# A change to a kernel

A Trainium2 kernel in raw Bass. Each change is traced through the code before it is run; then its result is given, and at the end why.

## The inputs

From the reference program:

~~~python
D_MODEL = 1024
BATCH = 1
SEQ = 1024
DEPTH = 1
POOL_WINDOWS = (2, 4, 8, 16)
POOL_GROUP = D_MODEL // 8
POOL_WIDTH = POOL_GROUP * len(POOL_WINDOWS)
N_HEADS = 8
HEAD_DIM = 64
ATTN_WIDTH = N_HEADS * HEAD_DIM
KV_LATENT = 128
IDX_HEADS = 8
IDX_DIM = 64
TOPK_MAX = 256
Q_BLOCK = 128
D_FF = 4 * D_MODEL
NUM_BUCKETS = 32
MAX_DISTANCE = 128
MAX_EXACT = NUM_BUCKETS // 2
ALPHA = (2 * DEPTH) ** 0.25
BETA = (8 * DEPTH) ** -0.25
LN_EPS = 1e-5
MIX_WIDTH = POOL_WIDTH + ATTN_WIDTH
SPLIT_SIZES = (POOL_WIDTH, ATTN_WIDTH, KV_LATENT, IDX_HEADS * IDX_DIM, IDX_DIM, IDX_HEADS)
D_IN = sum(SPLIT_SIZES)
SPLIT_POINTS = tuple(int(v) for v in np.cumsum(SPLIT_SIZES)[:-1])
kernel_name = "hymba_pool_dsa_deepnorm_trunk"
_drawn_inputs = setup_inputs
def setup_inputs(seed: int = 0) -> dict:
    key = jax.random.key(seed)
    ks = jax.random.split(key, 20)
    def nrm(k, shape, scale):
        return jax.random.normal(k, shape, jnp.float32) * scale
    L = DEPTH
    return {
        "x": nrm(ks[0], (BATCH, SEQ, D_MODEL), 1.0),
        "emb_ln_g": 1.0 + nrm(ks[1], (D_MODEL,), 0.02),
        "emb_ln_b": nrm(ks[2], (D_MODEL,), 0.02),
        "rel_bias": nrm(ks[3], (NUM_BUCKETS, N_HEADS), 0.5),
        "w_in": nrm(ks[4], (L, D_MODEL, D_IN), D_MODEL ** -0.5),
        "pool_w": nrm(ks[5], (L, len(POOL_WINDOWS), POOL_GROUP, POOL_GROUP), POOL_GROUP ** -0.5),
        "pool_scale": 1.0 + nrm(ks[6], (L, POOL_WIDTH), 0.02),
        "kv_norm_g": 1.0 + nrm(ks[7], (L, KV_LATENT), 0.02),
        "w_uk": nrm(ks[8], (L, KV_LATENT, N_HEADS, HEAD_DIM), KV_LATENT ** -0.5),
        "w_uv": nrm(ks[9], (L, KV_LATENT, N_HEADS, HEAD_DIM), KV_LATENT ** -0.5 * BETA),
        "w_o": nrm(ks[10], (L, MIX_WIDTH, D_MODEL), MIX_WIDTH ** -0.5 * BETA),
        "ln1_g": 1.0 + nrm(ks[11], (L, D_MODEL), 0.02),
        "ln1_b": nrm(ks[12], (L, D_MODEL), 0.02),
        "w_up": nrm(ks[13], (L, D_MODEL, D_FF), D_MODEL ** -0.5),
        "w_down": nrm(ks[14], (L, D_FF, D_MODEL), D_FF ** -0.5 * BETA),
        "ln2_g": 1.0 + nrm(ks[15], (L, D_MODEL), 0.02),
        "ln2_b": nrm(ks[16], (L, D_MODEL), 0.02),
    }
def setup_inputs(seed=0):
    import zlib
    import numpy as np
    out = dict(_drawn_inputs(seed))
    spreads = {}
    factors = {'emb_ln_b': 2.691,
     'rel_bias': 6.246,
     'pool_scale': 8.0,
     'kv_norm_g': 8.0,
     'ln1_g': 2.713,
     'ln1_b': 2.799,
     'ln2_g': 2.853,
     'ln2_b': 2.857}
    for name, (base, spread) in spreads.items():
        noise = np.random.default_rng([zlib.crc32(name.encode()), seed]).standard_normal(out[name].shape)
        drawn = base * np.exp(spread * noise) if base else spread * noise
        out[name] = __import__('jax').numpy.asarray(drawn.astype(out[name].dtype))
    for name, factor in factors.items():
        out[name] = (out[name] * factor).astype(out[name].dtype)
    return out
~~~

## The kernel

This version passes the check below. Parts that the changes do not touch are left out, as marked.

~~~python
from contextlib import ExitStack
import numpy as np
import concourse.bass as bass
from concourse import mybir
F32 = mybir.dt.float32
F32R = mybir.dt.float32r
ALU = mybir.AluOpType
ACT = mybir.ActivationFunctionType
P = 128
S = 1024
D = 1024
KT = D // P
CHUNK = 512
CB = CHUNK // P
NB = S // P
HEADS = 8
HD = 64
# ... lines 18 to 28 left out
NEAR = 2 * P
FWIN = NEAR + P
# ... lines 31 to 45 left out
    return hot
def chunk_uses(c):
# ... lines 48 to 54 stand in the diff
        out = []
        for step in range(32 * c, 32 * c + 32 + 5):
            out += attention_step(c, step)
        return out
    names = ["vecs"] + [("xT", 0, k) for k in range(KT)] + chunk_uses(0)
    names += [("near", n) for n in range(4)] + [("ql", 0, h) for h in range(HEADS)]
# ... lines 61 to 67 stand in the diff
    return names
def block_head(m):
    c, r = divmod(m, 32)
    pair, r = divmod(r, 2 * HEADS)
    return CB * c + 2 * pair + r % 2, r // 2
def attention_step(c, step):
    lo, hi = 32 * c, 32 * c + 32
    out = []
    if step % 2 == 1 and lo <= step - 3 < hi:
        out += [("pv", (step - 3) // 2)]
    if step < hi:
        out += [("tr", step, t) for t in range((block_head(step)[0] + 4) // 4)]
    if step % 4 == 2 and lo <= step - 6 < hi:
# ... lines 81 to 86 stand in the diff
    G = {name: k for k, name in enumerate(uses)}
    TR = {name: n + 1 for n, name in enumerate(name for name in uses if name[0] == "tr")}
    VALUES = {name: n + 1 for n, name in enumerate(name for name in uses if name[0] == "vv")}
    EV = {name: sum(1 for n in uses[:k + 1] if n[0] not in ("proj", "rT", "pv")) for name, k in G.items()}
# ... lines 91 to 97 left out
    with ExitStack() as ctx:
# ... lines 99 to 104 left out
        def bank(name):
            if name[0] == "x1T" and name[2] == 1:
                return g_bank[(G[name] - name[3] + 2 + name[3] % 2) % 4]
            return g_bank[G[name] % 4]
        arena_at = -(-nc.sbuf_base // 32) * 32
        sb("arena", [P, (arena_at - nc.sbuf_base + int(116.25 * KB)) // 4])
        def part(name, kb, shape, dt=F32):
            return nc.alloc_sbuf_tensor_at(name, shape, dt, offset=arena_at + int(kb * KB))
# ... lines 113 to 122 left out
        near_up = part("near_up", 32, [P, HEADS, NEAR])
        wuk_raw = part("wuk_raw", 32, [P, HEADS * HD])
        hots = part("hots", 34, [NBUCKET, FWIN])
        bias_row = part("bias_row", 35.5, [HEADS, FWIN])
# ... lines 127 to 141 left out
        gains = part("gains", 104.25, [P, 2, D])
        latT = part("latT", 112.25, [P, S])
        v_part = [part(f"v_part{n}", kb, [P, D], F32R) for n, kb in enumerate((72, 76, 104.25, 108.25, 112.25))]
# ... lines 145 to 154 left out
        lat_val = part("lat_val", 78.25, [P, CB, LAT])
        val = part("val", 80.25, [P, 2, CHUNK])
# ... lines 157 to 162 stand in the diff
        emb_rows_g = part("emb_rows_g", 88.25, [P, 2, D])
        emb_stage = part("emb_stage", 96.25, [P, 2, D])
        rows = sb("rows", [P, CB, D])
# ... lines 166 to 173 left out
        wuv_hi = sb("wuv_hi", [P, HEADS * HD], F32R)
        wuv_lo = sb("wuv_lo", [P, HEADS * HD], F32R)
# ... lines 176 to 189 left out
        csum = sb("csum", [P, NB])
        crstd = sb("crstd", [P, NB])
        top8 = sb("top8", [P, 2, 8])
        neg_max = sb("neg_max", [P, 2])
        exp_sum = sb("exp_sum", [P, 2, 4])
        exp_rec = sb("exp_rec", [P, 2, 4])
# ... lines 196 to 203 stand in the diff
        def other_half(v):
            return other0[:, v // 2 % 2, :] if v < 16 else qT[:, 0, v // 2 % 2 * 2 * P:v // 2 % 2 * 2 * P + 2 * P]
# ... lines 206 to 216 left out
        x_in = [sem(f"x_in{b}") for b in range(NB)]
# ... lines 218 to 222 left out
        rows_in = sem("rows_in")
        spilled = sem("spilled")
        bias_out = sem("bias_out")
        bias_in = sem("bias_in")
        stored = sem("stored")
        g_full = sem("g_full")
        g_evac = sem("g_evac")
        bias_row_ready = sem("bias_row_ready")
# ... lines 231 to 239 left out
        xhat_ready = sem("xhat_ready")
        proj_full = sem("proj_full")
        emb_rows = sem("emb_rows")
# ... lines 243 to 250 left out
        iq_lo_ready = sem("iq_lo_ready")
# ... lines 252 to 265 left out
        wuv_lo_ready = sem("wuv_lo_ready")
        v_lo_ready = sem("v_lo_ready")
        cells_zero = sem("cells_zero")
        pv_full = sem("pv_full")
# ... lines 270 to 275 left out
        latT_hi_ready = sem("latT_hi_ready")
# ... lines 277 to 293 left out
        wo_added = sem("wo_added")
        y_added = sem("y_added")
# ... lines 296 to 302 stand in the diff
        U = {name: n for n, name in enumerate(units)}
        dve_lo = [n for n in units if n in (("ik", 0), ("c", 0), ("iq", 0, 0), ("iq", 0, 1), ("iq", 0, 2), ("iq", 0, 3))
                  or n[:2] == ("mlp", 1) or n[:3] == ("wo", 1, 1)]
        pool_lo = [n for n in units if n not in dve_lo]
        LO = {name: (lo_dve, n + 1) for n, name in enumerate(dve_lo)}
        LO.update({name: (lo_pool, n + 1) for n, name in enumerate(pool_lo)})
# ... lines 309 to 324 left out
        def wait_unit_done(eng, c, g, j, past=0):
            if j < GT:
                eng.wait_ge(g_full, g * GT + (past * GT + EV[("mlp", c, 0)] + j))
# ... lines 328 to 333 left out
        def wait_product(eng, name):
            if name[0] == "mlp":
                wait_unit_done(eng, name[1], name[2] // GUNITS, name[2] % GUNITS)
            elif name[0] != "wo":
                eng.wait_ge(g_full, EV[name])
# ... lines 339 to 342 left out
        def split_lo(eng, name, sem_lo, at=None):
            n = U[name]
            eng.wait_ge(hi_ready, n + 1 if at is None else at)
            eng.tensor_tensor(parts_of(name, lo_tile(name)), parts_of(name, wring[n % 4]),
                              parts_of(name, hi_tile(name)).bitcast(F32), ALU.subtract).then_inc(sem_lo, 1)
# ... lines 348 to 352 left out
        def _(sp):
# ... lines 354 to 396 left out
            def load_stage(b):
                sp.wait_ge(spilled, 16 * (NB + max(b - 1, 0)))
                sp.dma_start(emb_stage[:, b % 2, :], spilld[CB + b]).then_inc(stage_in, 16)
            def store_stage(b):
                sp.wait_ge(emb_rows, CB + b + 1)
                sp.dma_start(spilld[CB + b], emb_stage[:, b % 2, :]).then_inc(spilled, 16)
            def load_mlp_unit(c, g, j):
                first = U[("mlp", c, 0)]
                sem_lo, lo_base = LO[("mlp", c, 0)]
# ... lines 406 to 415 left out
            def store(b):
                sp.wait_ge(out_rows, b + 1)
                sp.dma_start(outd[b], rows[:, b, :]).then_inc(stored, 16)
            def load_units(names):
                for name in names:
                    load_unit(name)
            for b in range(CB):
                sp.dma_start(rows[:, b, :], xd[b]).then_inc(x_in[b], 16)
# ... lines 424 to 428 left out
            load_unit(units[1])
            load_unit(units[2])
            load_unit(units[3])
            sp.dma_start(wuk_raw[:, :], w_uk.rearrange("o c h d -> (o c) (h d)")).then_inc(late_in, 16)
            sp.dma_start(relb[:, :], rel_bias).then_inc(late_in, 16)
            sp.dma_start(hots[:, :], buckets).then_inc(late_in, 16)
# ... lines 435 to 455 stand in the diff
            sp.wait_ge(spilled, 16 * NB)
            sp.wait_ge(g_full, EV[("xT", 1, KT - 1)])
# ... lines 458 to 464 stand in the diff
            load_units(units[U[("wo", 1, 0, 0)]:U[("wo", 1, 1, 0)]])
            sp.wait_ge(spilled, 16 * (NB + CB))
            sp.wait_ge(masked, 64)
            for b in range(CB):
                sp.dma_start(score[:, b, :], spilld[CB + b]).then_inc(rows_in, 16)
            sp.wait_ge(pv_full, 32)
# ... lines 471 to 473 left out
            for n, (b, at) in enumerate(LAST_ROWS):
                sp.wait_ge(out_rows, CB + n + 1)
                sp.dma_start(outd[CB + b][:, at], score[:, b, at]).then_inc(stored, 16)
            sp.wait_ge(stored, 16 * (NB + 1))
        def pooling(eng, c, link):
            for g, w in enumerate(WINDOWS):
                u = uT[:, g % 2, :]
                eng.wait_ge(g_evac, EV[("u", c, g)])
# ... lines 482 to 491 left out
                if g >= 2:
                    eng.wait_ge(g_full, EV[("po", c, g - 2)])
# ... lines 494 to 497 left out
                at = w - 1 if c == 0 else 0
# ... lines 499 to 502 left out
        def x_lo(eng, what, c, sem_lo, affine=None):
            for k in range(KT):
                if affine and k % 2:
                    gain, bias = affine
                    eng.wait_ge(g_evac, EV[(what, c, k)])
                    eng.tensor_scalar(val[:, k % 2, :], bank((what, c, k))[:, :], gain[:, k:k + 1], bias[:, k:k + 1],
                                      ALU.mult, ALU.add).then_inc(val_ready, 1)
                    eng.wait_ge(val_ready, (0 if what == "xT" else 4 + 4 * c) + k // 2 + 1)
                eng.wait_ge(g_evac, EV[(what, c, k)])
                eng.tensor_tensor(xlo[:, k, :], val[:, k % 2, :], xhi[:, k, :].bitcast(F32), ALU.subtract).then_inc(sem_lo, 1)
# ... lines 513 to 532 left out
        def keys_queries_lo(eng, c, link, between=None):
            eng.wait_ge(g_evac, EV[("ik", c)])
            at = slice(c * CHUNK, (c + 1) * CHUNK)
# ... lines 536 to 549 left out
        def mlp_lo(eng, c, g, last, before=None):
# ... lines 551 to 563 left out
        def _(pool):
# ... lines 565 to 578 left out
            for i in range(2):
                pool.memset(score[:, i, 0:CHUNK], 0.0).then_inc(const_steps, 1)
# ... lines 581 to 586 left out
            def link(ins):
                steps[0] += 1
                ins.then_inc(pool_steps, 1)
                pool.wait_ge(pool_steps, steps[0])
            def inverse_std(l, blocks=range(CB)):
                eps = EPS / ALPHA ** 2 if l in (LN2_0, LN2_1) else EPS
                for b in blocks:
                    n = 4 * l + b
                    pool.wait_ge(stats_ready, n + 1)
                    pool.tensor_scalar(rstd[:, n:n + 1], mean_var[:, n, 1:2], eps, None, ALU.add).then_inc(var_eps, 1)
                    pool.wait_ge(var_eps, n + 1)
                    pool.tensor_tensor(rstd[:, n:n + 1], rstd[:, n:n + 1], power[:, :], ALU.pow).then_inc(rstd_ready, 1)
            def latents_inverse_rms(c):
                at = slice(CB * c, CB * c + CB)
                pool.wait_ge(csum_ready, CB * c + CB)
                link(pool.tensor_scalar(crstd[:, at], csum[:, at], 1.0 / LAT, EPS, ALU.mult, ALU.add))
                pool.tensor_tensor(crstd[:, at], crstd[:, at], power[:, :].to_broadcast([P, CB]), ALU.pow)\
                    .then_inc(crstd_ready, 1)
# ... lines 605 to 610 left out
            def spread_reciprocals(w):
                if w >= 2:
                    pool.wait_ge(rec_full, w - 1)
                if w == 8:
                    pool.wait_ge(g_evac, EV[("ql", 1, 3)])
                pool.wait_ge(rec_ready, w + 1)
                pool.tensor_copy(rec_rows(w).rearrange("p (e h d) -> p e h d", e=2, h=2),
# ... lines 618 to 624 stand in the diff
                            pool.memset(pair_slot(tiles, 16 * c + v)[:, k, 0, :].bitcast(F32), 0.0).then_inc(cells_zero, 1)
                for m in range(32 * c, 32 * c + 32):
                    i, h = block_head(m)
                    length = (i + 1) * P
                    near = min(NEAR, length)
# ... lines 630 to 633 left out
                    if h == 0 and length > NEAR:
                        pool.tensor_copy(mask[:, m % 2, 0:length - NEAR], score[:, i % CB, 0:length - NEAR])
                    pool.tensor_tensor(mask[:, m % 2, length - near:length], score[:, i % CB, length - near:length],
                                       near_bias[:, h, NEAR - near:NEAR], ALU.add).then_inc(mask_full, 1)
# ... lines 638 to 651 stand in the diff
                row = emb_stage[:, b % 2, :]
                link(pool.tensor_tensor(row, row, emb_rows_g[:, 0, :], ALU.mult))
                pool.tensor_tensor(row, row, emb_rows_g[:, 1, :], ALU.add).then_inc(emb_rows, 1)
            def add_y(c, g, nh):
                pool.wait_ge(g_full, EV[("x1T", c, 1, KT // 2 - 1)])
                for b in range(CB):
                    pool.wait_ge(y_evac, g * 8 + (8 * GROUPS * c + 4 * nh + b + 1 + CB))
                    piece = rows_of(c)[:, b, nh * 512:nh * 512 + 512]
                    pool.tensor_tensor(piece, piece, y_stage[:, b, :], ALU.add).then_inc(y_added, 1)
            def lo(*names):
# ... lines 662 to 671 stand in the diff
            lo(("q", 0, 3))
            inverse_std(EMB1, [2, 3])
            diagonals((2, 3))
            lo(("ik", 1), ("c", 1))
            x_lo(pool, "xT", 1, x_lo_pool)
            lo(("iq", 1, 0), ("iq", 1, 1))
            def ahead(p):
                if p == 1:
                    latents_inverse_rms(1)
                unit = units[U[("iq", 1, p)] + 2]
                lo(unit)
# ... lines 683 to 692 stand in the diff
            inverse_std(LN1_0)
            def add_at(c, g):
# ... lines 695 to 717 left out
        def _(dve):
# ... lines 719 to 727 left out
            def normalize(l, c):
                for b in range(CB + 1):
# ... lines 730 to 732 left out
                    if b > 0:
                        n = 4 * l + b - 1
                        dve.wait_ge(rstd_ready, n + 1)
                        nc.vector.tensor_scalar(rows[:, b - 1, :], rows[:, b - 1, :], mean_var[:, n, 0:1], rstd[:, n:n + 1],
                                                ALU.subtract, ALU.mult).then_inc(xhat_ready, 1)
# ... lines 738 to 770 left out
            def select_pair():
# ... lines 772 to 787 left out
                nc.vector.tensor_scalar(s, w[0], TAKEN, NEG, ALU.is_equal, ALU.mult).then_inc(mask_ready, 1)
# ... lines 789 to 814 left out
            def mask_logits(m):
# ... lines 816 to 819 left out
                if m >= 2:
                    i2 = block_head(m - 2)[0]
                    dve.wait_ge(g_full, EV[("tr", m - 2, (i2 + 4) // 4 - 1)])
# ... lines 823 to 825 left out
            def probabilities_lo(m):
                i = block_head(m)[0]
                for t in range((i + 4) // 4):
                    name = ("tr", m, t)
                    n = min(4, i + 1 - 4 * t)
                    at = slice(4 * t, 4 * t + n)
                    dve.wait_ge(g_evac, EV[name])
                    nc.vector.tensor_tensor(pair_slot(probs_lo, m // 2)[:, at, m % 2, :],
                                            bank(name)[:, 0:n * P].rearrange("p (k q) -> p k q", k=n),
                                            pair_slot(probs_hi, m // 2)[:, at, m % 2, :].bitcast(F32),
# ... lines 836 to 843 stand in the diff
                dve.wait_ge(g_evac, EV[name])
                nc.vector.scalar_tensor_tensor(out=qlat_lo[:, h, :], in0=bank(name)[:, :], scalar=HD ** -0.5,
                                               in1=qlat_hi[:, h, :].bitcast(F32), op0=ALU.mult, op1=ALU.subtract)\
                    .then_inc(qlat_lo_ready, 1)
# ... lines 848 to 854 stand in the diff
                name = ("pv", v)
                main, other = halves(v)
                dve.wait_ge(pv_full, v + 1)
                nc.vector.tensor_copy(other_half(v)[main, :], bank(name)[other, 0:2 * P]).then_inc(pv_other, 1)
                dve.wait_ge(pv_other, v + 1)
                nc.vector.tensor_tensor(att_outT[main, v // 2 % 4, pair_tokens(v)], bank(name)[main, 0:2 * P], other_half(v)[main, :],
                                        ALU.add).then_inc(folded, 1)
# ... lines 862 to 864 left out
            def scale_heads(w):
# ... lines 866 to 868 left out
                nc.vector.tensor_tensor(a, a, bank(("rT", w))[:, 0:2 * P], ALU.mult).then_inc(heads_normed, 1)
            def attention(c):
# ... lines 871 to 879 stand in the diff
                        fold((step - 4) // 2)
                    if step % 4 == 1 and 32 * c <= step - 5 < 32 * c + 32:
                        reciprocals((step - 5) // 4)
                    if step % 4 == 3 and 32 * c <= step - 7 < 32 * c + 32:
                        scale_heads((step - 7) // 4)
                    if step == 32 * c + 34:
                        mix_lo(c, 0)
            def mix_lo(c, n):
                raw, hi_part, lo_part = ((pool_out[c], pool_hi, pool_lo_part), (att_outT, att_hi, att_lo))[n]
# ... lines 889 to 892 left out
            def x1_norm(c, l, b):
# ... lines 894 to 897 left out
                chain(nc.vector.scalar_tensor_tensor(out=y, in0=y, scalar=mean_var[:, n, 0:1], in1=gains[:, 0, :],
                                                     op0=ALU.subtract, op1=ALU.mult))
                dve.wait_ge(rstd_ready, n + 1)
                nc.vector.scalar_tensor_tensor(out=y, in0=y, scalar=rstd[:, n:n + 1], in1=gains[:, 1, :],
# ... lines 902 to 908 stand in the diff
                        dve.wait_ge(proj_full, n + 1)
                        piece = rows_of(c)[:, b, nh * 512:nh * 512 + 512]
                        nc.vector.scalar_tensor_tensor(out=piece, in0=piece, scalar=ALPHA, in1=bank(("proj", c, nh, b))[:, :],
                                                       op0=ALU.mult, op1=ALU.add).then_inc(wo_added, 1)
# ... lines 913 to 947 left out
            def add_last(nh, b):
                piece = score[:, b, nh * 512:nh * 512 + 512]
                nc.vector.scalar_tensor_tensor(out=piece, in0=wide[b // 2][:, (b % 2) * 512:(b % 2) * 512 + 512],
                                               scalar=1.0 / ALPHA, in1=piece, op0=ALU.mult, op1=ALU.add).then_inc(y_evac, 1)
# ... lines 952 to 954 left out
            for step in normalize(EMB0, 0):
                pass
            split_lo(dve, ("ik", 0), lo_dve)
            x_lo(dve, "xT", 0, x_lo_dve, (emb_g, emb_b))
# ... lines 959 to 964 stand in the diff
                if n < 4:
# ... lines 966 to 978 stand in the diff
            for d in range(32, 48):
                add_score(d)
            for i in range(CB, NB):
                select(i)
            latents_lo(1)
# ... lines 984 to 1002 left out
        def _(act):
            def full(name):
                act.wait_ge(g_full, EV[name])
            def copy_out(name, out_ap, in_ap, func=ACT.Copy, **kw):
                full(name)
                nc.scalar.activation(out_ap, in_ap, func, **kw).then_inc(g_evac, 1)
            def transposed(c, what, g, b, sem_lo, lo_before):
                for k in range(KT):
# ... lines 1011 to 1014 left out
                    elif c == 1:
                        act.wait_ge(iq_lo_ready, 4)
# ... lines 1017 to 1019 left out
                    nc.scalar.activation(xhi[:, k, :], bank(name)[:, :], ACT.Identity, **affine).then_inc(g_evac, 1)
            def hi(name):
# ... lines 1022 to 1033 left out
                nc.scalar.activation(parts_of(name, hi_tile(name)), parts_of(name, wring[n % 4]), ACT.Copy).then_inc(hi_ready, 1)
# ... lines 1035 to 1037 left out
            def keys_queries(c):
                hi_after(("ik", c))
                ps = bank(("ik", c))
                at = slice(c * CHUNK, (c + 1) * CHUNK)
                full(("ik", c))
                act.wait_ge(x_lo_pool if c else x_lo_dve, KT)
                nc.scalar.activation(val[0:KEYW, 0, :], ps[0:KEYW, :], ACT.Copy)
                nc.scalar.activation(key_hi[0:HD, at], ps[0:HD, :], ACT.Copy)
                nc.scalar.activation(key_hi[HD:P, at], ps[0:HD, :], ACT.Copy).then_inc(g_evac, 1)
                hi_after(("c", c))
                copy_out(("c", c), val[:, 1, :], bank(("c", c))[:, :])
                if c == 0:
                    copy_out("wuk", wukT[:, :, :], bank("wuk")[:, :].rearrange("p (k c) -> p k c", k=4))
                    copy_out("bias", bias_row[:, :], bank("bias")[0:HEADS, 0:FWIN])
                    act.wait_ge(g_evac, EV["bias"])
                    act.sem_inc(bias_row_ready, 1)
                    act.wait_ge(late_in, 16 * 5)
                    nc.scalar.activation(wuv_hi[:, :], wuv_raw[:, :], ACT.Copy).then_inc(wuv_hi_ready, 1)
                for p in range(4):
# ... lines 1057 to 1062 left out
                    if p >= 2:
                        act.wait_ge(iq_lo_ready, 4 * c + p - 1)
# ... lines 1065 to 1067 left out
                    nc.scalar.activation(iq2[HD:P, 2 * p + 1, :], ps[HD:P, :], ACT.Copy, scale=HD ** -0.5).then_inc(g_evac, 1)
                    if p == 0:
# ... lines 1070 to 1072 left out
                        act.wait_ge(g_evac, EV[("cR", c)])
# ... lines 1074 to 1076 left out
                    if p == 2:
                        act.wait_ge(crstd_ready, c + 1)
                        act.wait_ge(csum_ready, CB * c + CB)
                        for b in range(CB):
# ... lines 1081 to 1086 stand in the diff
                if n >= 2:
                    act.wait_ge(score_added, n - 1)
                nc.scalar.activation(relu_sb[:, n % 2, 0:(i + 1) * P], wide[n % 2][:, 0:(i + 1) * P], ACT.Relu)\
                    .then_inc(relu_ready, 1)
            def products(c):
# ... lines 1092 to 1097 stand in the diff
                    hi_after(name)
                    if name[0] == "q":
                        copy_out(name, qT[:, n, :], bank(name)[:, :])
# ... lines 1101 to 1107 left out
                    unit += 1
            def latent_queries(c, heads=range(HEADS)):
# ... lines 1110 to 1116 stand in the diff
                act.wait_ge(masked, m + 1)
                p = logit[:, m % 2, 0:(i + 1) * P]
                nc.scalar.activation(p, p, ACT.Exp, scale=-1.0, bias=neg_max[:, m % 2:m % 2 + 1],
                                     accum_out=exp_sum[:, m // 4 % 2, m % 4:m % 4 + 1]).then_inc(exp_ready, 1)
# ... lines 1121 to 1128 stand in the diff
                    for name in attention_step(c, step):
                        ps = bank(name)
                        if name[0] == "tr":
# ... lines 1132 to 1134 left out
                            if m % 2 == 0 and m >= 4:
                                act.wait_ge(pv_full, m // 2 - 1)
# ... lines 1137 to 1142 left out
            def mix_hi(c, n):
# ... lines 1144 to 1147 left out
                else:
                    act.wait_ge(g_evac, EV[("tr", 32 * c + 31, c)])
                for k in range(4):
                    nc.scalar.activation(part[:, k, :], raw[:, k, :], ACT.Copy).then_inc(mix_hi_ready, 1)
            def x1_hi(c, half, pieces):
                for kp in pieces:
                    name = ("x1T", c, half, kp)
                    full(name)
                    nc.scalar.activation(x1_at(xhi, half, kp), x1_bank(name), ACT.Copy).then_inc(g_evac, 1)
# ... lines 1157 to 1168 left out
            def mlp(c, g, last, past=0, dotted=False):
                base, evacs, first = G[("mlp", c, 0)], EV[("mlp", c, 0)] + GT * past, U[("mlp", c, 0)] + GUNITS * past
                for j in range(GUNITS):
# ... lines 1172 to 1177 left out
                    if j >= GT and u == 3 and not (c == 1 and last):
                        for b in range(CB):
# ... lines 1180 to 1182 left out
                            nc.scalar.activation(y_stage[:, b, :], wide[b // 2][:, (b % 2) * 512:(b % 2) * 512 + 512],
                                                 ACT.Copy, scale=1.0 / ALPHA).then_inc(y_evac, 1)
# ... lines 1185 to 1195 left out
                    if j < GT:
                        act.wait_ge(h_lo_ready[c], g * GT + (past * GT + j + 1))
                        nc.scalar.activation(relu_h[:, j % 2, :], g_bank[(base + j) % 4][:, :], ACT.Relu).then_inc(g_evac, 1)
                        act.wait_ge(g_evac, g * GT + (evacs + j))
# ... lines 1200 to 1209 left out
            act.wait_ge(g_evac, EV["vecs"])
# ... lines 1211 to 1215 left out
            for n in range(4):
                copy_out(("near", n), near_bias[:, 2 * n:2 * n + 2, :],
                         bank(("near", n))[:, :].rearrange("p (h n) -> p h n", h=2))
            act.wait_ge(score_added, 16)
            latent_queries(0)
# ... lines 1221 to 1228 stand in the diff
            mlp_groups(0)
            latent_queries(1)
            act.wait_ge(y_added, CB + 8 * GROUPS)
            act.wait_ge(spilled, 16 * (NB + CB))
# ... lines 1233 to 1236 left out
        def _(pe):
            def free(name):
                if G[name] >= 4:
# ... lines 1240 to 1249 left out
                    else:
                        pe.wait_ge(g_evac, EV[before])
# ... lines 1252 to 1261 left out
            def transposes(name, parts):
# ... lines 1263 to 1269 left out
                last.then_inc(g_full, 1)
# ... lines 1271 to 1273 left out
            def evacuated(name):
                pe.wait_ge(g_evac, EV[name])
# ... lines 1276 to 1293 left out
            def three_passes(out_ap, w_hi, w_lo, m_hi, m_lo, first, last):
                nc.tensor.matmul(out_ap, w_hi, m_hi, start=first, stop=False)
                nc.tensor.matmul(out_ap, w_hi, m_lo, start=False, stop=False)
                return nc.tensor.matmul(out_ap, w_lo, m_hi, start=False, stop=last)
# ... lines 1298 to 1307 left out
            def project(name, x_parts=None):
# ... lines 1309 to 1311 left out
                column_products(bank(name)[0:m, :], R[name] % 2, x_parts).then_inc(g_full, 1)
            def keys_queries(c):
                project(("ik", c), ("xT", c))
                project(("c", c))
                if c == 0:
# ... lines 1317 to 1319 left out
                    nc.tensor.matmul(bank("bias")[0:HEADS, 0:FWIN], relb[:, :], hots[:, :], start=True, stop=True).then_inc(g_full, 1)
# ... lines 1321 to 1326 left out
                last.then_inc(g_full, 1)
# ... lines 1328 to 1335 left out
            def dot(n):
                i, h = dot_of(n)
                if n in (0, 16):
                    pe.wait_ge(key_lo_ready, n // 16 + 1)
                    pe.wait_ge(iq_lo_ready, 4 * (n // 16) + 4)
# ... lines 1341 to 1349 left out
            def latent_queries(c, heads=range(HEADS)):
                evacuated(("q", c, 3))
                for h in heads:
# ... lines 1353 to 1355 left out
                    nc.tensor.matmul(bank(name)[:, :], wukT[half, h // 2, :], qT[half, h // 2, :],
                                     start=True, stop=True).then_inc(g_full, 1)
# ... lines 1358 to 1363 stand in the diff
                        free(name)
                        nc.tensor.matmul(bank(name)[:, :], poolw[:, g, :], pooledT[:, g % 2, :],
                                         start=True, stop=True).then_inc(g_full, 1)
                        continue
# ... lines 1368 to 1371 left out
                    unit += 1
# ... lines 1373 to 1382 stand in the diff
                if m >= 32:
# ... lines 1384 to 1387 left out
                at = slice(i % CB * P, i % CB * P + P)
# ... lines 1389 to 1397 left out
            def attention(c):
                lo, hi = 32 * c, 32 * c + 32
# ... lines 1400 to 1402 left out
                else:
                    pe.wait_ge(relu_ready, 48)
# ... lines 1405 to 1412 stand in the diff
                        logits(step + 2)
                    for name in attention_step(c, step):
# ... lines 1415 to 1419 left out
                        elif name[0] == "pv":
                            v = name[1]
                            i, h = block_head(2 * v + 1)
                            pe.wait_ge(probs_lo_ready, TR[("tr", 2 * v + 1, (i + 4) // 4 - 1)])
# ... lines 1424 to 1430 stand in the diff
                                                            start=k == 0 and tiles is probs_hi,
                                                            stop=k == i and tiles is probs_lo)
                            last.then_inc(pv_full, 1)
# ... lines 1434 to 1440 left out
            def output_projection(c):
                pe.wait_ge(masked, 32 * c + 32)
                for nh, u, b in projection_steps():
                    name = ("wo", c, nh, u)
                    if b == 0:
                        pe.wait_ge(*LO[name])
# ... lines 1447 to 1449 left out
                    at = slice(b * P, b * P + P)
# ... lines 1451 to 1472 left out
            def first_units(c, half):
                for j in range(2):
                    name = ("mlp", c, j)
                    pe.wait_ge(*LO[name])
                    out = bank(name)[:, half * 2 * P:half * 2 * P + 2 * P]
                    h, l = k_columns(whi[R[name] % 2]), k_columns(wlo[R[name] % 2])
                    at = slice(half * 2 * P, half * 2 * P + 2 * P)
# ... lines 1480 to 1487 left out
            def down_products(c, g, nh, b, u, slot_hi, slot_lo):
                h, l = k_pairs(slot_hi), k_pairs(slot_lo)
                acc = wide[b // 2][:, (b % 2) * 512:(b % 2) * 512 + 512]
                at = slice(b * P, b * P + P)
# ... lines 1492 to 1575 left out
    args.append(nc.dram_tensor("bias_rows", (HEADS, FWIN), F32).ap())
# ... lines 1577 to 1580 left out
~~~

## The check

Each version is built for the chip and then run in the instruction-level simulator with its race detector on. The run must end, and the outputs must be finite and agree with the reference within bounds. A version can fail by a data race, a semaphore race, a deadlock, NaN or inf, wrong values, a read of memory that it has not written, or a refusal by the build. The simulator fills memory that was never written with NaN and refuses most reads of bytes that still belong to an earlier tile.

## Change 1, to the kernel above

~~~diff
--- before.py
+++ after.py
@@ -48,7 +48,7 @@
     uses = [("ik", c), ("c", c)] + (["wuk", "bias"] if c == 0 else []) + [("iq", c, 0), ("iw", c), ("cR", c)] + [("iq", c, p) for p in (1, 2, 3)] + [("cT", c)]
     return uses + tokens_queries(c)
 def tokens_queries(c):
-    order = ("u0 u1 u2 po0 u3 po1 q0 po2 q1 po3 q2 q3", "q0 q1 q2 u0 u1 u2 po0 u3 po1 q3 po2 po3")[c]
+    order = ("u0 u1 vv0 u2 vv1 po0 u3 vv2 po1 q0 vv3 po2 q1 po3 q2 q3", "q0 q1 q2 u0 u1 u2 po0 u3 po1 q3 po2 po3")[c]
     return [(name[:-1], c, int(name[-1])) for name in order.split()]
 def psum_uses():
     def attention(c):
@@ -61,7 +61,7 @@
     names += [("xT", 1, k) for k in range(KT)] + chunk_uses(1)
     for c in range(2):
         names += [("ql", 1, h) for h in range(HEADS)] if c else []
-        names += [("vv", c, k) for k in ((0, 1, 2, 3), (2, 3, 4, 5, 6, 7))[c]]
+        names += [("vv", 1, k) for k in range(2, NB)] if c else []
         names += attention(c) + [("proj", c, nh, b) for nh in range(2) for b in range(CB)]
         names += [("x1T", c, half, kp) for half in range(2) for kp in range(KT // 2)]
         names += [("mlp", c, n) for n in range(GROUPS * GT)]
@@ -81,6 +81,7 @@
         out += [("rT", (step - 6) // 4)]
     return out
 LAST_STEP = 32 + 5
+LAST_UNIT = ("q", 1, 3)
 def layer(nc, x, emb_ln_g, emb_ln_b, rel_bias, w_in, pool_w, pool_scale, kv_norm_g, w_uk, w_uv, w_o,
           ln1_g, ln1_b, w_up, w_down, ln2_g, ln2_b, buckets, spill, bias_rows, out):
     uses = psum_uses()
@@ -157,6 +158,8 @@
         latT_hi = part("latT_hi", 80.25, [P, S], F32R)
         work = part("work", 84.25, [P, S])
         latT_lo = part("latT_lo", 84.25, [P, S], F32R)
+        latT0_hi = part("latT0_hi", 84.25, [P, CHUNK], F32R)
+        latT0_lo = part("latT0_lo", 86.25, [P, CHUNK], F32R)
         pool_out0 = part("pool_out0", 88.25, [P, 4, CHUNK])
         key_hi = part("key_hi", 96.25, [P, S], F32R)
         key_lo = part("key_lo", 100.25, [P, S], F32R)
@@ -196,8 +199,9 @@
         def pair_slot(tiles, v):
             return tiles[0][:, CB * (v % 2):CB * (v % 2) + CB, :, :] if v < 16 else tiles[v % 2][:, :, :, :]
         v_tiles = v_keep + v_part + [whi[1]]
-        def v_pairs(k):
-            return v_tiles[k][:, :].rearrange("p (a b d) -> p a b d", a=4, b=4)
+        def v_pairs(c, k):
+            tile = v_part[k] if c == 0 and k >= 2 else v_tiles[k]
+            return tile[:, :].rearrange("p (a b d) -> p a b d", a=4, b=4)
         def halves(v):
             e = block_head(2 * v)[1] % 2
             return slice(e * HD, e * HD + HD), slice(HD - e * HD, 2 * HD - e * HD)
@@ -296,7 +300,7 @@
         units = []
         for c in range(2):
             units += [("ik", c), ("c", c)] + [("iq", c, p) for p in range(4)]
-            units += [name for name in tokens_queries(c) if name[0] != "po"]
+            units += [name for name in tokens_queries(c) if name[0] in ("u", "q")]
         for c in range(2):
             units += [("wo", c, nh, u) for nh in range(2) for u in range(4)]
             units += [("mlp", c, j) for j in range(GROUPS * GUNITS)]
@@ -435,21 +439,22 @@
             sp.dma_start(wuv_raw[:, :], w_uv.rearrange("o c h d -> (o c) (h d)")).then_inc(late_in, 16)
             sp.dma_start(poolw[:, :, :], pool_w.rearrange("o g c d -> c (o g) d")).then_inc(late_in, 16)
             load_gains(emb_ln_g.rearrange("(o d) -> o d", o=1), emb_ln_b.rearrange("(o d) -> o d", o=1))
-            load_units(units[4:7])
+            load_units(units[4:8])
+            sp.wait_ge(bias_row_ready, 1)
+            sp.dma_start(bias_rows, bias_row[:, :]).then_inc(bias_out, 16)
             for b in range(CB):
-                sp.wait_ge(xhat_ready, b + 1)
+                load_units(units[8 + b:9 + b])
+                if b == 1:
+                    sp.wait_ge(bias_out, 16)
+                    sp.wait_ge(wuv_lo_ready, 1)
+                    sp.dma_start(near_up[:, :, :], bass.AP(tensor=bias_rows.tensor, offset=0,
+                                                           ap=[[1, P], [FWIN, HEADS], [1, NEAR]])).then_inc(bias_in, 16)
+                sp.wait_ge(emb_rows, b + 1)
                 sp.dma_start(spilld[b], rows[:, b, :]).then_inc(spilled, 16)
             sp.wait_ge(spilled, 16 * CB)
-            sp.wait_ge(g_full, EV[("xT", 0, KT - 1)])
             for b in range(CB):
                 sp.dma_start(rows[:, b, :], xd[CB + b]).then_inc(x_in[CB + b], 16)
-            sp.wait_ge(bias_row_ready, 1)
-            sp.dma_start(bias_rows, bias_row[:, :]).then_inc(bias_out, 16)
-            sp.wait_ge(bias_out, 16)
-            sp.wait_ge(wuv_lo_ready, 1)
-            sp.dma_start(near_up[:, :, :], bass.AP(tensor=bias_rows.tensor, offset=0, ap=[[1, P], [FWIN, HEADS], [1, NEAR]])
-                         ).then_inc(bias_in, 16)
-            load_units(units[7:U[("iq", 1, 3)]])
+            load_units(units[12:U[("iq", 1, 3)]])
             for b in range(CB):
                 sp.wait_ge(xhat_ready, CB + b + 1)
                 sp.dma_start(spilld[CB + b], rows[:, b, :]).then_inc(spilled, 16)
@@ -458,7 +463,7 @@
             for b in range(CB):
                 sp.dma_start(rows[:, b, :], spilld[b]).then_inc(rows_in, 16)
             load_units(units[U[("iq", 1, 3)]:U[("wo", 0, 1, 0)]])
-            sp.wait_ge(emb_rows, CB)
+            sp.wait_ge(pv_full, 16)
             load_gains(ln1_g, ln1_b)
             load_units(units[U[("wo", 0, 1, 0)]:U[("mlp", 0, 0)]])
             load_mlp(0)
@@ -618,7 +623,7 @@
                                  exp_rec[:, w % 2, :].rearrange("p (h e) -> p e h", h=2).unsqueeze(3).to_broadcast([P, 2, 2, HD]))\
                     .then_inc(rec_spread, 1)
             def head_masks(c):
-                pool.wait_ge(g_full, EV[("po", 1, 3)])
+                pool.wait_ge(g_full, EV[LAST_UNIT])
                 for v in range(2):
                     for k in (CB * c + 1, CB * c + 3):
                         for tiles in (probs_hi, probs_lo):
@@ -638,14 +643,11 @@
                     if m % 4 == 3 and m - 7 >= 32 * c:
                         spread_reciprocals((m - 7) // 4)
                 spread_reciprocals(8 * c + 7)
-            def emb_gains():
+            def emb_gains(b):
                 pool.wait_ge(gains_in, 32)
-                for b in range(CB):
-                    pool.wait_ge(rows_in, 16 * (b + 1))
-                    link(pool.tensor_tensor(rows[:, b, :], rows[:, b, :], gains[:, 0, :], ALU.mult))
-                    yield b
-                    pool.tensor_tensor(rows[:, b, :], rows[:, b, :], gains[:, 1, :], ALU.add).then_inc(emb_rows, 1)
-                    yield b
+                pool.wait_ge(g_full, EV[("xT", 0, KT - 1)])
+                link(pool.tensor_tensor(rows[:, b, :], rows[:, b, :], gains[:, 0, :], ALU.mult))
+                pool.tensor_tensor(rows[:, b, :], rows[:, b, :], gains[:, 1, :], ALU.add).then_inc(emb_rows, 1)
             def staged_gains(b):
                 pool.wait_ge(emb_gain_in, 32)
                 pool.wait_ge(stage_in, 16 * (b + 1))
@@ -662,10 +664,16 @@
                 for name in names:
                     split_lo(pool, name, lo_pool)
             inverse_std(EMB0)
+            pool.wait_ge(*LO[("iq", 0, 1)])
+            emb_gains(0)
+            emb_gains(1)
+            latents_inverse_rms(0)
             pool.wait_ge(wuv_hi_ready, 1)
             pool.tensor_tensor(wuv_lo[:, :], wuv_raw[:, :], wuv_hi[:, :].bitcast(F32), ALU.subtract).then_inc(wuv_lo_ready, 1)
-            latents_inverse_rms(0)
-            lo(*units[U[("u", 0, 0)]:U[("q", 0, 2)]])
+            emb_gains(2)
+            lo(("u", 0, 0))
+            emb_gains(3)
+            lo(*units[U[("u", 0, 0)] + 1:U[("q", 0, 2)]])
             inverse_std(EMB1, [0])
             lo(("q", 0, 2))
             inverse_std(EMB1, [1])
@@ -683,10 +691,7 @@
                 pool.wait_ge(*LO[unit])
             pool.wait_ge(*LO[("iq", 1, 1)])
             keys_queries_lo(pool, 1, link, ahead)
-            gained = emb_gains()
-            for name in units[U[("iq", 1, 3)] + 3:U[("wo", 0, 0, 2)]]:
-                lo(name)
-                next(gained)
+            lo(*units[U[("iq", 1, 3)] + 3:U[("wo", 0, 0, 2)]])
             head_masks(0)
             lo(*units[U[("wo", 0, 0, 2)]:U[("mlp", 0, 0)]])
             lo(("mlp", 0, 0), ("mlp", 0, 1))
@@ -836,8 +841,9 @@
                                             ALU.subtract).then_inc(probs_lo_ready, 1)
             def latents_lo(c):
                 at = slice(0, CHUNK * (c + 1))
+                hi_part, lo_part = ((latT0_hi, latT0_lo), (latT_hi, latT_lo))[c]
                 dve.wait_ge(latT_hi_ready, c + 1)
-                nc.vector.tensor_tensor(latT_lo[:, at], latT[:, at], latT_hi[:, at].bitcast(F32), ALU.subtract)\
+                nc.vector.tensor_tensor(lo_part[:, :], latT[:, at], hi_part[:, :].bitcast(F32), ALU.subtract)\
                     .then_inc(latT_lo_ready, 1)
             def latent_query_lo(h):
                 name = ("ql", 1, h)
@@ -848,7 +854,7 @@
             def values_lo(c, k):
                 name = ("vv", c, k)
                 dve.wait_ge(g_evac, EV[name])
-                v = v_pairs(k)
+                v = v_pairs(c, k)
                 nc.vector.tensor_tensor(v[:, :, 1:3, :], bank(name)[:, :].rearrange("p (a e d) -> p a e d", a=4, e=2),
                                         v[:, :, 0:4:3, :].bitcast(F32), ALU.subtract).then_inc(v_lo_ready, 1)
             def fold(v):
@@ -871,9 +877,9 @@
                 for step in range(32 * c, 32 * c + 32 + 5):
                     if step < 32 * c + 32:
                         mask_logits(step)
-                    if step == 32 * c:
-                        for k in ((0, 1, 2, 3), (2, 3, 4, 5, 6, 7))[c]:
-                            values_lo(c, k)
+                    if step == 32:
+                        for k in range(2, NB):
+                            values_lo(1, k)
                     if 32 * c + 2 <= step < 32 * c + 34:
                         probabilities_lo(step - 2)
                     if step % 2 == 0 and 32 * c <= step - 4 < 32 * c + 32:
@@ -902,7 +908,8 @@
                                                op0=ALU.mult, op1=ALU.add).then_inc(x1_rows, 1)
             def add_residual(c, l):
                 dve.wait_ge(rows_in, 16 * CB * (c + 1))
-                dve.wait_ge(emb_rows, CB * (c + 1))
+                if c:
+                    dve.wait_ge(emb_rows, 2 * CB)
                 for nh, u, b in projection_steps():
                     n = 8 * c + 4 * nh + b
                     if u == 3:
@@ -959,6 +966,7 @@
             split_lo(dve, ("c", 0), lo_dve)
             split_lo(dve, ("iq", 0, 0), lo_dve)
             keys_queries_lo(dve, 0, chain, lambda p: split_lo(dve, dve_lo[3 + p], lo_dve) if p < 3 else None)
+            latents_lo(0)
             pooled = pooling(dve, 0, chain)
             normalized = normalize(EMB1, 1)
             for n in range(8):
@@ -966,13 +974,15 @@
                     next(pooled)
                 add_score(2 * n)
                 add_score(2 * n + 1)
+                if 1 <= n <= 4:
+                    values_lo(0, n - 1)
                 if n >= 3:
                     next(normalized)
+            dve.wait_ge(g_full, EV[("vv", 0, 3)])
             select_pair()
             for g in pooling(dve, 1, chain):
                 pass
             dve.wait_ge(masks01_ready, 2)
-            latents_lo(0)
             attention(0)
             mix_lo(0, 1)
             add_residual(0, LN1_0)
@@ -1081,6 +1091,9 @@
                             at_b = crstd[:, CB * c + b:CB * c + b + 1]
                             nc.scalar.activation(lat_val[:, b, :], craw[:, b, :], ACT.Copy, scale=at_b).then_inc(lat_ready, 1)
                 copy_out(("cT", c), latT[:, c * CHUNK:(c + 1) * CHUNK], bank(("cT", c))[:, :], scale=kv_g)
+                if c == 0:
+                    act.wait_ge(g_evac, EV[("cT", 0)])
+                    nc.scalar.activation(latT0_hi[:, :], latT[:, 0:CHUNK], ACT.Copy).then_inc(latT_hi_ready, 1)
             def relu_dots(n):
                 i = dot_of(n)[0]
                 act.wait_ge(dots_full, n + 1)
@@ -1092,6 +1105,10 @@
                 unit = 0
                 for name in tokens_queries(c):
                     n = name[2]
+                    if name[0] == "vv":
+                        act.wait_ge(emb_rows, CB)
+                        values_hi(0, n)
+                        continue
                     if name[0] == "po":
                         copy_out(name, pool_out[c][:, n, :], bank(name)[:, :], scale=pscale[:, n:n + 1])
                         continue
@@ -1110,7 +1127,7 @@
                 for h in heads:
                     copy_out(("ql", c, h), (qlat_hi if c else qlatT)[:, h, :], bank(("ql", c, h))[:, :], scale=HD ** -0.5)
             def values_hi(c, k):
-                copy_out(("vv", c, k), v_pairs(k)[:, :, 0:4:3, :],
+                copy_out(("vv", c, k), v_pairs(c, k)[:, :, 0:4:3, :],
                          bank(("vv", c, k))[:, :].rearrange("p (a e d) -> p a e d", a=4, e=2))
             def exps(m):
                 i = block_head(m)[0]
@@ -1121,8 +1138,8 @@
             def attention(c):
                 lo, hi = 32 * c, 32 * c + 32
                 exps(lo)
-                for k in ((0, 1, 2, 3), (2, 3, 4, 5, 6, 7))[c]:
-                    values_hi(c, k)
+                for k in range(2, NB) if c else ():
+                    values_hi(1, k)
                 for step in range(lo, lo + LAST_STEP):
                     if step + 1 < hi:
                         exps(step + 1)
@@ -1221,8 +1238,6 @@
             transposed(1, "xT", emb_g, emb_b, x_lo_pool, 0)
             keys_queries(1)
             products(1)
-            act.wait_ge(iq_lo_ready, 2 * CB)
-            nc.scalar.activation(latT_hi[:, 0:CHUNK], latT[:, 0:CHUNK], ACT.Copy).then_inc(latT_hi_ready, 1)
             attention(0)
             output_projection(0)
             nc.scalar.activation(latT_hi[:, :], latT[:, :], ACT.Copy).then_inc(latT_hi_ready, 1)
@@ -1358,6 +1373,9 @@
             def products(c):
                 unit = 0
                 for name in tokens_queries(c):
+                    if name[0] == "vv":
+                        values(0, name[2])
+                        continue
                     if name[0] == "po":
                         g = name[2]
                         pe.wait_ge(pooled_ready, 4 * c + g + 1)
@@ -1373,10 +1391,11 @@
             def values(c, k):
                 name = ("vv", c, k)
                 at = slice(k * P, k * P + P)
+                hi_part, lo_part = ((latT0_hi, latT0_lo), (latT_hi, latT_lo))[c]
                 pe.wait_ge(wuv_lo_ready, 1)
                 pe.wait_ge(latT_lo_ready, c + 1)
                 free(name)
-                three_passes(bank(name)[:, :], latT_hi[:, at], latT_lo[:, at], wuv_hi[:, :], wuv_lo[:, :], True, True)\
+                three_passes(bank(name)[:, :], hi_part[:, at], lo_part[:, at], wuv_hi[:, :], wuv_lo[:, :], True, True)\
                     .then_inc(g_full, 1)
             def logits(m):
                 i, h = block_head(m)
@@ -1405,8 +1424,8 @@
                     pe.wait_ge(latT_lo_ready, 2)
                 logits(lo)
                 logits(lo + 1)
-                for k in ((0, 1, 2, 3), (2, 3, 4, 5, 6, 7))[c]:
-                    values(c, k)
+                for k in range(2, NB) if c else ():
+                    values(1, k)
                 pe.wait_ge(cells_zero, 8 * c + 8)
                 for step in range(lo, lo + LAST_STEP):
                     if step + 2 < hi:
@@ -1424,7 +1443,7 @@
                             pe.wait_ge(v_lo_ready, VALUES[("vv", c, (3, 5)[c] if i < 6 else 7)])
                             free(name)
                             for k in range(i + 1):
-                                v_both = v_pairs(k)[:, h // 2, 2 * (h % 2):2 * (h % 2) + 2, :].rearrange("p b d -> p (b d)")
+                                v_both = v_pairs(c, k)[:, h // 2, 2 * (h % 2):2 * (h % 2) + 2, :].rearrange("p b d -> p (b d)")
                                 for tiles in (probs_hi, probs_lo):
                                     last = nc.tensor.matmul(bank(name)[:, 0:2 * P], v_both,
                                                             pair_slot(tiles, v)[:, k, :, :].rearrange("p h q -> p (h q)"),
~~~

### Trace

1. Hunks in order.
   - `tokens_queries(0)` gains vv0..vv3; `psum_uses` drops the c=0 values before attention.
   - `LAST_UNIT = ("q", 1, 3)` is new.
   - `latT0_hi` (84.25) and `latT0_lo` (86.25), 2 KiB each, are new; they alias `work` and `latT_lo`.
   - `v_pairs(c, k)` moves c=0, k=2,3 to `v_part[2]` and `v_part[3]`.
   - `units` keeps only u and q.
   - SP: earlier bias trip, spill after `emb_rows`, gains reload after `pv_full` 16.
   - `head_masks` waits on `LAST_UNIT`. `emb_gains(b)` runs before the spill.
   - DVE: `latents_lo`, `values_lo`, `attention` and `add_residual` change, and a wait on vv3 comes before `select_pair`.
   - ACT: `latT0_hi` is written after cT, `values_hi` moves into `products`, and a wait on `iq_lo_ready` goes.
   - PE: values move into `products`, with new operands.

2. PSUM numbering. Four names are added in chunk 0 and four removed before attention(0), so every name outside that stretch has the same G modulo 4. PE, ACT and DVE all take vv(0,0..3) in list order, and `EV` and `VALUES` are computed from that list. PE's `values` increments `g_full` and ACT's `copy_out` increments `g_evac`, so counts match. `continue` skips `unit += 1`, and `units` holds ik, c, iq0..3, then u0..u3, q0..q3 as 6..13, so the weight numbering agrees.

3. Bank reuse. The run is iq3, cT, u0, u1, vv0, u2, vv1, po0, u3, vv2, po1, q0, vv3, po2, q1, po3, q2, q3. Four after vv0 is u3, after vv1 po1, after vv2 po2, after vv3 q2. Each must await DVE's `v_lo_ready`. The body of `free` is left out; `VALUES` gives the numbers 1..4 that it would need.

4. Does that make a cycle with DVE? For n=1, DVE does pooling g1, scores 2 and 3, then `values_lo(0, 0)`, which needs only vv0, issued before u3. For n=2, pooling g2 needs u2 and `g_full` of po0; po0 follows vv1 and needs pooled 1. Then vv1. For n=3, pooling g3 needs u3 (free after n=1) and po1 (free after n=2). For n=4, vv3 comes after q0, and q2 needs only n=4. No cycle.

5. Does ACT block too long on `act.wait_ge(emb_rows, CB)`? Pool's order is the wait on LO iq(0,1), which DVE gives at p=0; gains 0 and 1; latents; wuv_lo; gain 2; lo u0; gain 3; lo u1. The fourth `emb_rows` needs wuv_hi (ACT, before the iq loop) and hi of u0, which u0's own product needs before vv0. u1's lo follows gain 3 without needing vv0. It drains.

6. SP ring of four. `units[4:8]` ends at u1, needing unit 3's lo. Trip b=0 loads unit 8, needing iq(0,2) lo; b=1 loads unit 9, needing iq(0,3) lo; b=2 loads unit 10, needing u0's lo, which Pool does after gain 2; b=3 loads unit 11, needing u1's lo, after gain 3. No Pool step before those waits on the spills. In b=1 `wuv_lo_ready` follows `latents_inverse_rms(0)`, whose sums come from chunk 0's cR. `load_units(units[12:...])` continues with no gap or repeat. The loads of x chunk 1 serve DVE's first `normalized` trip at n=3. All reachable.

7. Rows. `emb_gains` writes `rows` in place; the last reader of the normalized rows is PE's transposes, closed by `pool.wait_ge(g_full, EV[("xT", 0, KT - 1)])`. The multiply is linked before the add. The spill waits `emb_rows` b+1, and the x loads wait 16*CB, the full sum over four DMAs, which the Trainium skill's DMA page requires before data counts as landed. `add_residual(0)` then gets rows with gains already applied through `rows_in`; chunk 1 still waits 8, and staged rows count from 5. The arithmetic is unchanged.

8. The bias trip now starts before the spills. `near_up` (32..40) overlies `wuk_raw`, `hots` and `bias_row`. `bias_out` 16 closes `bias_row`; `wuv_lo_ready` follows `wuv_hi`, which ACT does after evacuating wuk and bias, so PE's reads are over. It closes.

9. v tiles. For c=0, k=2,3 lie at 104.25 and 108.25, exactly `gains` (8 KiB). Gains readers are the four `emb_gains`; ACT writes after `emb_rows` 4. Does the ln1 load overwrite live values? `sp.wait_ge(pv_full, 16)` counts v=0..15, all of attention(0), and each increment rides on the last matmul. SP holds back units from wo(0,1,0); Pool needs those only after `head_masks(0)`, and PE only in the output projection. No deadlock. `v_keep` (k=0,1) is now written earlier; its placement is left out. For c=1, `v_tiles` addressing is as before, and vv(1,2..7) are written anew, so the moved k=2,3 are not read under the old address.

10. latT0. ACT writes `latT0_hi` after `g_evac` of cT; DVE's `latents_lo(0)` waits `latT_hi_ready` 1 and writes 512 columns; PE's `values` waits `latT_lo_ready` 1. Columns k*128 for k=0..3 fit 512. For c=1, `latT_hi` is written whole over 1024 and `lo_part[:, :]` matches `latT[:, 0:1024]`. Who else touches 84.25..88.25 in between? `work` is used by selection; `dve.wait_ge(g_full, EV[("vv", 0, 3)])` puts `select_pair` behind the last PE read. `pool_out0` begins at 88.25 and `val` ends at 84.25. Scratch in left-out lines cannot be judged.

11. The removed `act.wait_ge(iq_lo_ready, 2 * CB)` guarded `val` (80.25) against an early `latT_hi` write. That write is gone; the remaining one comes after attention(0) and the output projection, long past those reads.

12. `head_masks` now starts after q(1,3), not po(1,3). Its memsets go to `probs_hi` and `probs_lo`: two tiles of 8 × 2 × 128 fp32, 16 KiB each, the size of `xhi` and `xlo`. q3 is the last reader of x, while po2 and po3 read `poolw` and `pooledT`. If the alias is with x, the wait suffices. Mask writes may also begin earlier; their placement and leading waits are left out. No printed line shows a conflict.

13. Engine rules: the new PSUM readers are ACT and DVE only, Pool touches SBUF alone, and `values_lo` has one PSUM input. The Trainium skill's PSUM page bars same-bank access by two engines; ACT evacuates, then DVE reads after `g_evac`.

14. Weighing. No fault follows from the printed lines. The riskiest new access is the selection overwriting `latT0` through `work`, closed by the wait on `g_full` of vv3; next are the ln1 gains over v tiles, closed by `pv_full` 16. Residual risk lies in the hidden placement of `v_keep`, the mask buffers and pooling buffers. The forecast is a pass.

Verdict before the run: it passes the check (chance of passing: 77 in 100).

### Result

The version deadlocked.

~~~text
DeadlockException: Deadlock detected!
simulate(): machine quiescent with 33 timeline(s) still parked — deadlock:
  core 0 I-2049: parked on SemWait { wait: SyncWait { sync_type: semaphore, id: 122, ant_name: Some("g_evac"), wait_mode: sem_ge_imm, wait_value: Some(158), wait_reg: None }, receive_overhead_ns: 7 }
  core 0 I-239: parked on SemWait { wait: SyncWait { sync_type: semaphore, id: 163, ant_name: Some("pv_full"), wait_mode: sem_ge_imm, wait_value: Some(16), wait_reg: None }, receive_overhead_ns: 0 }
  core 0 I-3708: parked on SemWait { wait: SyncWait { sync_type: semaphore, id: 169, ant_name: Some("heads_normed"), wait_mode: sem_ge_imm, wait_value: Some(8), wait_reg: None }, receive_overhead_ns: 8 }
[cut]
~~~

## Why change 1 failed

Another version passed the same check. Against the failing version:

~~~diff
--- before.py
+++ after.py
@@ -877,7 +877,7 @@
                 for step in range(32 * c, 32 * c + 32 + 5):
                     if step < 32 * c + 32:
                         mask_logits(step)
-                    if step == 32:
+                    if c and step == 32:
                         for k in range(2, NB):
                             values_lo(1, k)
                     if 32 * c + 2 <= step < 32 * c + 34:
~~~

The DVE's attention loop is `for step in range(32 * c, 32 * c + 32 + 5)`, so for c=0 it runs steps 0 to 36. The old guard `if step == 32 * c` fired once per call. The new `if step == 32` fires at c=1's first trip and also in c=0's tail. There `values_lo(1, k)` waits for `EV[("vv", 1, 2)]`.

The printed use order puts 117 counted names up to the first x1T group, then the first MLP names, 8 ql and the vv. That is 126 + `GROUPS * GT`, and 158 if the product is 32, so I-2049 is likely this wait.

ACT issues that evacuation only in attention(1). DVE stops before `probabilities_lo(30)` and `(31)`. PE's pv(15) waits on `probs_lo_ready` for head-block 31, so `pv_full` stops at 15 and SP (likely I-239) stays parked at 16. `scale_heads(6)` ran at step 31; `scale_heads(7)`, due at 35, never does, so `heads_normed` stays at 7 against 8.

The repair's `if c and step == 32` removes the call in attention(0), a cure. The rule comes from the code: in-order DVE work waits on an increment that depends on its own later work. A chip would hang too, by the same waits (not run).

The trace in hindsight. No step visited `if step == 32:`. Step 1 folded the hunk into "attention ... change", and steps 4 and 10 followed DVE only up to `select_pair`. The loops of attention(0) were never run by hand. Its range ends at 36, as `LAST_STEP = 32 + 5` also shows, so trip 32 meets the new condition with c=0. The printed `psum_uses` puts `("vv", 1, k)` after all of attention(0).

Step 9 is false where it says of `pv_full` 16 "No deadlock". It assumed that all sixteen pv products complete, without checking that DVE reaches `probabilities_lo(31)`. Step 14 ranked that same wait as closing a risk, and its "No fault follows from the printed lines" is false: the loop range, the new guard and the use order are all printed.

Step 12's size can be misread: one tile of 8 × 2 × 128 fp32 is 8 KiB per partition, and it is the two tiles of `probs_hi` (or of `probs_lo`) together that make 16 KiB. This does not bear on the result.

To carry over. When a guard that depended on the loop's base, such as `step == 32 * c`, becomes a constant, list every call whose range contains that constant. A software-pipelined loop with tail trips, whose index runs on from call to call, reaches into the next call's first index.
